# A change to a kernel

A Trainium2 kernel in Tile. Each change is traced through the code before it is run; then its result is given, and at the end why.

## The inputs

From the reference program:

~~~python
D_MODEL = 1024
BATCH = 1
SEQ = 256
DEPTH = 1
CHUNK = 64
SB_BLOCK = 128
SB_HEADS = 8
SB_HEAD_DIM = 64
SB_WIDTH = SB_HEADS * SB_HEAD_DIM
RET_HEADS = 8
RET_QK_DIM = 64
RET_V_DIM = 128
RET_QK_WIDTH = RET_HEADS * RET_QK_DIM
RET_V_WIDTH = RET_HEADS * RET_V_DIM
IN_COLS = 3 * SB_WIDTH + 2 * RET_QK_WIDTH + 2 * RET_V_WIDTH
N_BRANCHES = 2
ROPE_BASE = 10000.0
N_GROUPS = 4
EXPERTS_PER_GROUP = 4
N_EXPERTS = N_GROUPS * EXPERTS_PER_GROUP
TOP_K_IN_GROUP = 2
D_FF_EXPERT = 512
EPS = 1e-6
DEPTH_2 = 2
CTX_LEN = 256
GRID_W = 64
HEAD_DIM = 64
N_MOD = 9
D_FF = 2816
NEG_INF = -1e30
NA_HEADS = 4
NA_WIN_H_MAX = 8
NA_WIN_W = 16
NA_QCB = 16
NA_KCB = 32
NA_WIDTH = NA_HEADS * HEAD_DIM
POOL_WINDOWS = (2, 4, 8, 16)
POOL_GROUPS = 4
POOL_WIDTH = 256
POOL_GC = POOL_WIDTH // POOL_GROUPS
GQA_Q_HEADS = 8
GQA_KV_HEADS = 2
GQA_GROUP = GQA_Q_HEADS // GQA_KV_HEADS
GQA_QB = 128
GQA_Q_WIDTH = GQA_Q_HEADS * HEAD_DIM
GQA_KV_WIDTH = GQA_KV_HEADS * HEAD_DIM
ROPE_THETA = 10000.0
def setup_inputs(seed=0):
    out = dict(first_inputs(seed))
    for name, value in second_inputs(seed + 1).items():
        if name != "x":
            out[name + "_2"] = value
    return out
def setup_inputs(seed=0):
    import zlib
    import numpy as np
    out = dict(_drawn_inputs(seed))
    spreads = {}
    factors = {'b_gate': 4.472,
     'ret_norm_g': 8.0,
     'b_group_router': 8.0,
     'b_expert_router': 4.138,
     'norm_final_g': 2.752,
     'na_rpb_2': 21.489,
     'q_norm_g_2': 8.0,
     'k_norm_g_2': 8.0,
     'norm_ffn_g': 2.675}
    for name, (base, spread) in spreads.items():
        noise = np.random.default_rng([zlib.crc32(name.encode()), seed]).standard_normal(out[name].shape)
        drawn = base * np.exp(spread * noise) if base else spread * noise
        out[name] = __import__('jax').numpy.asarray(drawn.astype(out[name].dtype))
    for name, factor in factors.items():
        out[name] = (out[name] * factor).astype(out[name].dtype)
    return out
~~~

## The kernel

This version passes the check below. Parts that the changes do not touch are left out, as marked.

~~~python
from contextlib import ExitStack
import numpy as np
import concourse.bass as bass
import concourse.tile as tile
from concourse import mybir
F32 = mybir.dt.float32
F32R = mybir.dt.float32r
I32 = mybir.dt.int32
AF = mybir.ActivationFunctionType
ALU = mybir.AluOpType
AX = mybir.AxisListType
PSUM = bass.MemoryType.PSUM
D = 1024
KD = 8
S = 256
T2 = 512
EPS = 1e-6
# ... lines 18 to 27 left out
def shape_constants():
# ... lines 29 to 33 left out
    ones = np.ones((128, 128), f4)
# ... lines 35 to 67 left out
    for h in range(8):
        lg = np.log1p(-(2.0 ** (-5.0 - h)))
        s_, t_ = p[:, None], p[None, :]
        same = (s_ // 64) == (t_ // 64)
# ... lines 72 to 75 left out
    pc = np.zeros((128, 2, 256), f4)
    for j in range(2):
        for m in range(128):
            w = (2, 4, 8, 16)[j * 2 + m // 64]
            lo = np.clip(t - w // 2, 0, 256)
            hi = np.clip(t - w // 2 + w, 0, 256)
# ... lines 82 to 84 left out
    c0 = np.clip(qc - 8, 0, 48)
# ... lines 86 to 92 left out
    before = (p[:, None] < p[None, :]).astype(f4)
# ... lines 94 to 101 left out
    slot = np.tile(np.arange(64, dtype=f4), (128, 1))
# ... lines 103 to 109 left out
def vec_rows(inputs):
    rows = []
# ... lines 112 to 116 left out
    return np.ascontiguousarray(np.concatenate(rows, axis=0))
class Stop(Exception):
    pass
def body(tc, I, out, probe=None):
# ... lines 121 to 126 left out
    for _ in main:
        for _ in range(n):
            if next(side, None) is None:
                break
    for _ in side:
        pass
class Builder:
    def __init__(self, tc, I, out, ctx, probe):
        self.tc, self.I, self.out, self.ctx, self.probe = tc, I, out, ctx, probe
        self.nc = tc.nc
        self.const = self.pool("const", 1)
        self.raw = self.pool("raw", 3)
        self.scr = self.pool("scr", 7)
        self.ps = self.pool("ps", 1, space=PSUM)
        self.raw_more, self.raw_loop, self.raw_n = None, None, 0
    def pool(self, name, bufs, **k):
        return self.ctx.enter_context(self.tc.tile_pool(name=name, bufs=bufs, **k))
    def sub(self, name, bufs):
        return self.tc.tile_pool(name=name, bufs=bufs, reuse_waits="tile")
    def mm(self, name="mm"):
        return self.ps.tile([128, 512], F32, tag="mm", name=name, bufs=4)
    def a2(self, name="a2"):
        return self.ps.tile([128, 2, 512], F32, tag="a2", name=name, bufs=2)
    def s512(self, name="sc"):
        return self.scr.tile([128, 512], F32, tag="s", name=name)
    def small(self, shape, name, dt=F32):
        return self.scr.tile(shape, dt, tag="sm_" + name, name=name, bufs=2)
    def dump(self, name, ap):
        if self.probe and name == self.probe[0]:
            self.nc.sync.dma_start(self.probe[1], ap)
            raise Stop
# ... lines 158 to 164 left out
        return p.tile([128, 2048], F32, tag="raw", name="raw")
# ... lines 166 to 169 left out
    def rows(self, w, r0, k, c0, cols):
        return self.load(w[r0:r0 + 128 * k, c0:c0 + cols].rearrange("(k p) c -> p k c", p=128), k, cols)
# ... lines 172 to 179 left out
    def split_a(self, hi, lo, src):
        self.nc.scalar.activation(hi, src, AF.Copy)
        self.nc.vector.tensor_tensor(lo, src, hi.bitcast(F32), ALU.subtract)
# ... lines 183 to 185 left out
        mm = self.nc.tensor.matmul
# ... lines 187 to 193 left out
    def proj(self, w, r0, k, c0, ntile, act, n, cons):
        for c in range(0, ntile, 2):
            v = self.rows(w, r0, k, c0 + c * 128, 256)
            for i in range(2):
# ... lines 198 to 201 left out
                yield True
    def rsqrt(self, v, n, name):
        V = self.nc.vector
        sh = self.small([128, n], name + "_i", I32)
        V.tensor_scalar(sh, v.bitcast(I32), 1, None, ALU.logical_shift_right)
        y = self.small([128, n], name + "_y", I32)
        V.tensor_scalar(y, sh, -1.0, float(0x5F3759DF), ALU.mult, ALU.add)
        y = y.bitcast(F32)
        a = self.small([128, n], f"{name}_a")
        for it in range(3):
            V.tensor_tensor(a, y, y, ALU.mult)
            V.tensor_tensor(a, a, v, ALU.mult)
            V.tensor_scalar(a, a, -0.5, 1.5, ALU.mult, ALU.add)
            V.tensor_tensor(y, y, a, ALU.mult)
        return y
    def sumsq(self, v, ss, col, scale=None):
        nc = self.nc
        acc = None
        for j in range(KD):
            sq = self.s512("sq")[:, :S]
            hs = self.h[:, j, v * S:(v + 1) * S]
            if scale is None:
                nc.scalar.activation(sq, hs, AF.Square)
            else:
                nc.scalar.activation(sq, hs, AF.Square, scale=scale(j))
            if acc is None:
                acc = sq
            else:
                a2 = self.s512("sqa")[:, :S]
                nc.vector.tensor_tensor(a2, acc, sq, ALU.add)
                acc = a2
        for t in range(2):
            nc.tensor.matmul(ss[:, col + t:col + t + 1], acc[:, t * 128:(t + 1) * 128], self.ones[:, 0:1],
                             start=True, stop=True)
    def spread(self, r, name):
        n = r.shape[-1]
        rb = self.mm(name)
        for t in range(n):
            self.nc.tensor.transpose(rb[:, t * 128:(t + 1) * 128], r[:, t:t + 1].to_broadcast([128, 128]),
                                     self.ident)
        return rb[:, :n * 128]
    def rstd(self, v, name):
        ss = self.mm("ss")
        self.sumsq(v, ss, 0)
        m = self.small([128, 2], "nv")
        self.nc.vector.tensor_scalar(m, ss[:, :2], 1.0 / D, EPS, ALU.mult, ALU.add)
        return self.rsqrt(m, 2, "nr")
    def apply(self, v, rb, A, B, full=None):
        nc = self.nc
        sl = slice(v * S, (v + 1) * S)
        for j in range(KD):
            t = full[:, j, :] if full is not None else self.s512("xt")[:, :S]
            nc.vector.scalar_tensor_tensor(t, self.h[:, j, sl], A(j), rb, ALU.mult, ALU.mult)
            hi, lo = self.xH[:, j, sl], self.xL[:, j, sl]
            if full is not None:
                continue
            if B is None:
                self.split_a(hi, lo, t)
            else:
                nc.scalar.activation(hi, t, AF.Identity, bias=B(j))
                nc.vector.scalar_tensor_tensor(lo, t, B(j), hi.bitcast(F32), ALU.add, ALU.subtract)
    def norm2(self, l, n, v):
        rb = self.spread(self.rstd(v, "n2"), "rb")
        self.apply(v, rb, lambda j: self.amod[:, l, n, j, v:v + 1],
                   lambda j: self.mods[:, l, 3 * n * 8 + j, v:v + 1])
    def setup(self):
        nc, I = self.nc, self.I
        C = self.const
        sqc = C.tile([128, 896], F32, name="sqc")
        nc.scalar.dma_start(sqc[:, :256], I["k_sq"][:, :256])
        nc.gpsimd.dma_start(sqc[:, 256:], I["k_sq"][:, 256:])
        self.ident, self.ones, self.tri, self.perm1, self.perm2, self.flip, self.before = (
            sqc[:, i * 128:(i + 1) * 128] for i in range(7))
        self.h = C.tile([128, KD, T2], F32, name="h")
        self.xH = C.tile([128, KD, T2], F32R, name="xH")
        self.xL = C.tile([128, KD, T2], F32R, name="xL")
        self.load_tokens(I["x"], 0)
        self.vectors()
        k = C.tile([128, 136], F32, name="ksmall")
        nc.gpsimd.dma_start(k, I["k_small"])
        self.nam, self.bl2, self.rank4 = k[:, :64], k[:, 64:66], k[:, 66:70]
        self.sel2, self.slot = k[:, 70:72], k[:, 72:136]
        self.sT = C.tile([128, KD, 32], F32, name="sT")
# ... lines 285 to 290 stand in the diff
    def load_tokens(self, src, c0):
        nc = self.nc
        for t in range(2):
            for q in range(2):
                xt = self.s512("xt")
                nc.sync.dma_start(xt, src[0, t * 128:(t + 1) * 128, q * 512:(q + 1) * 512])
                p = self.mm("xp")
                for j in range(4):
                    nc.tensor.transpose(p[:, j * 128:(j + 1) * 128], xt[:, j * 128:(j + 1) * 128], self.ident)
                nc.vector.tensor_copy(self.h[:, q * 4:q * 4 + 4, c0 + t * 128:c0 + (t + 1) * 128],
                                      p.rearrange("p (j t) -> p j t", j=4))
    def vectors(self):
        nc, I, C = self.nc, self.I, self.const
        rows = self.s512("vrows")[:, :128]
        nc.scalar.dma_start(rows, I["vec_rows"])
        brow = self.s512("brow")[:72, :256].rearrange("p (l c) -> p l c", l=2)
        nc.scalar.dma_start(brow, I["b_ada_2"].rearrange("l (r c) -> r l c", c=128))
        self.voff, pos = {}, 0
        for name, n in VECS:
            self.voff[name] = pos
            pos += n
        self.vT = C.tile([128, 128], F32, name="vT")
        p = self.mm("vp")
        nc.tensor.transpose(p[:, :128], rows, self.ident)
        nc.vector.tensor_copy(self.vT, p[:, :128])
        self.bT = C.tile([128, 2, 72], F32, name="bT")
        p = self.mm("bp")
        for l in range(2):
            nc.tensor.transpose(p[:, l * 72:(l + 1) * 72], brow[:, l, :], self.ident[:72, :72])
        nc.vector.tensor_copy(self.bT, p[:, :144].rearrange("p (l j) -> p l j", l=2))
    def vec(self, name, j, n=1):
        o = self.voff[name] + j
        return self.vT[:, o:o + n]
    def ada(self, l, c):
        nc = self.nc
        ps = self.mm("ada_ps")
        for kh in range(2):
            w = self.rows(self.I["w_ada_2"][l], kh * 512, 4, c * 512, 512)
            for g in range(4):
                nc.tensor.matmul(ps[g * 32:(g + 1) * 32, :], self.sT[:, kh * 4 + g, :], w[:, g, :],
                                 start=(kh == 0), stop=(kh == 1))
        sb = self.s512("ada_s")
        nc.vector.tensor_copy(sb, ps)
        pt = self.mm("ada_t")
        for q in range(4):
            nc.tensor.matmul(pt[:, q * 2:q * 2 + 2], sb[:, q * 128:(q + 1) * 128], self.sel2,
                             start=True, stop=True)
        nc.vector.tensor_tensor(self.mods[:, l, c * 4:c * 4 + 4, :],
                                pt[:, :8].rearrange("p (q v) -> p q v", v=2),
                                self.bT[:, l, c * 4:c * 4 + 4, None].to_broadcast([128, 4, 2]), ALU.add)
        if c % 6 == 5:
            n = c // 6
            for v in range(2):
                nc.vector.scalar_tensor_tensor(
                    self.amod[:, l, n, :, v], self.mods[:, l, (3 * n + 1) * 8:(3 * n + 2) * 8, v], 1.0,
                    self.vec("ng", (l * 3 + n) * 8, 8), ALU.add, ALU.mult)
            nc.vector.tensor_scalar(self.gmod[:, l, n], self.mods[:, l, (3 * n + 2) * 8:(3 * n + 3) * 8, :],
                                    1.0 if n == 1 else 0.5, None, ALU.mult)
    def adas(self, l, cs):
        for c in cs:
            self.ada(l, c)
            yield True
    def ffn(self, l, n, up, dn, vs, side, after):
        nc = self.nc
        N = 256 * len(vs)
        full = slice(0, N)
        half = lambda v: slice(v * S, (v + 1) * S)
        with self.sub("hid", 8) as hp, self.sub("rawf", 4) as self.raw_more:
            f0 = 0
            for pi, nf in enumerate(PARTS):
                hid = []
                for c in range(nf // 2):
                    c0 = (f0 + 2 * c) * 128
                    va = self.rows(up, 0, KD, c0, 256)
                    vb = self.rows(up, 0, KD, NFF * 128 + c0, 256)
                    todo = []
                    for i in range(2):
                        cs = slice(i * 128, (i + 1) * 128)
                        p = self.a2("pab")
                        todo.append((self.split_w(va[:, :, cs]), p[:, 0, :]))
                        todo.append((self.split_w(vb[:, :, cs]), p[:, 1, :]))
# ... lines 372 to 377 left out
                        else:
                            for w, o in todo:
                                self.gemm(o[:, full], w, self.xact(full))
                        for z in range(0, len(todo), 2):
                            pa, pb = todo[z][1][:, full], todo[z + 1][1][:, full]
                            s = self.s512("fs")[:, full]
                            nc.scalar.activation(s, pa, AF.Silu)
                            t = self.s512("ft")[:, full]
                            nc.vector.tensor_tensor(t, s, pb, ALU.mult)
                            hH = hp.tile([128, N], F32R, tag="hH", name="hH")
                            hL = hp.tile([128, N], F32R, tag="hL", name="hL")
                            self.split_a(hH, hL, t)
                            hid.append((hH, hL))
# ... lines 391 to 402 left out
                else:
# ... lines 404 to 406 left out
                    for v in sorted(vs):
                        for d in range(KD):
                            cs = slice(d % 2 * 128, d % 2 * 128 + 128)
# ... lines 410 to 426 left out
    def block1(self):
        nc, I = self.nc, self.I
        w_in = I["w_in"][0]
        rb = self.spread(self.rstd(0, "n1"), "rb")
        self.apply(0, rb, lambda j: self.vec("mix", j), None)
        act = self.xact(slice(0, S))
        drain = lambda g: [None for _ in g]
# ... lines 434 to 436 left out
        with self.sub("wsp1", 4) as self.wsp, self.sub("b1", 1) as P:
# ... lines 438 to 455 left out
            def rcons(dst):
                def f(t, p):
                    s = self.s512("rs")[:, :S]
                    nc.scalar.activation(s, p, AF.Copy)
                    pp = self.mm("rp")[:, :S]
# ... lines 461 to 466 left out
            with self.sub("sb", 1) as Q, self.sub("sbw", 2) as W:
# ... lines 468 to 475 left out
                drain(self.proj(w_in, 0, KD, 0, 4, act, S, cp(q, 0.125)))
                drain(self.proj(w_in, 0, KD, 512, 4, act, S, cp(kt, 1.0)))
                drain(self.proj(w_in, 0, KD, 1024, 4, act, S, vcons(v)))
# ... lines 479 to 517 left out
                def sb():
                    st1, st2 = {}, {}
                    for i in range(6):
                        if i < 4:
                            st1[i] = sb1(i)
                            yield True
                        if 0 <= i - 1 < 4:
                            st2[i - 1] = sb2(*st1.pop(i - 1))
                            yield True
                        if 0 <= i - 2 < 4:
                            sb3(i - 2, st2.pop(i - 2))
                            yield True
                main = chain(self.proj(w_in, 0, KD, 1536, 4, act, S, rcons(rq)),
                             self.proj(w_in, 0, KD, 2048, 4, act, S, rcons(rk)),
                             self.proj(w_in, 0, KD, 2560, 8, act, S, vcons(rv)),
                             self.proj(w_in, 0, KD, 3584, 8, act, S,
                                       lambda t, p: nc.vector.tensor_copy(rg[:, t, :], p)))
                def both():
                    for i, z in enumerate(main):
                        if i % 4 == 3:
                            self.ada(0, i // 4)
                        yield z
                weave(both(), sb(), 1)
            with self.sub("rt", 1) as G, self.sub("rtw", 2) as W:
                gates = G.tile([128, 16, S], F32, name="gates")
                ys = G.tile([128, 8, S], F32, name="ys")
                hs = [slice(0, 64), slice(64, 128)]
                def ret():
                    ss = self.mm("yss")
                    prev = None
                    for hp in range(5):
                        st = None
                        if hp < 4:
                            sc = self.a2("rsc")
# ... lines 552 to 557 left out
                            st = W.tile([128, 2, 384], F32, name="st")
# ... lines 559 to 561 left out
                            yield True
                        if prev is not None:
                            g = hp - 1
                            y = self.mm("ry")
                            for a in range(2):
                                vs = slice((2 * g + a) * 128, (2 * g + a + 1) * 128)
# ... lines 568 to 572 left out
                            yv = ys[:, 2 * g:2 * g + 2, :]
                            nc.vector.tensor_copy(yv, y.rearrange("p (a t) -> p a t", a=2))
                            sq = self.s512("ysq")
                            nc.scalar.activation(sq, yv.rearrange("p a t -> p (a t)"), AF.Square)
                            for t in range(4):
                                c = g * 4 + t
                                nc.tensor.matmul(ss[:, c:c + 1], sq[:, t * 128:(t + 1) * 128],
                                                 self.ones[:, 0:1], start=True, stop=True)
                            yield True
                        prev = st
                    vv = self.small([128, 16], "yv")
                    nc.vector.tensor_scalar(vv, ss[:, :16], 1.0 / 128, EPS, ALU.mult, ALU.add)
                    r = self.rsqrt(vv, 16, "yr")
                    for h in range(8):
                        nc.scalar.activation(rg[:, h, :], rg[:, h, :], AF.Silu)
                    yield True
                    for hp in range(4):
                        rbp = self.spread(r[:, 4 * hp:4 * hp + 4], "yrb")
                        yv = ys[:, 2 * hp:2 * hp + 2, :]
                        nc.vector.tensor_tensor(yv, yv, rbp.rearrange("p (a t) -> p a t", a=2), ALU.mult)
                        for a in range(2):
                            h = 2 * hp + a
                            nc.vector.scalar_tensor_tensor(ys[:, h, :], ys[:, h, :], self.vec("ret", h),
                                                           rg[:, h, :], ALU.mult, ALU.mult)
                            self.split_a(yrH[:, h, :], yrL[:, h, :], ys[:, h, :])
                        yield True
                main = chain(
                    self.proj(I["w_gate"][0], 0, KD, 0, 16, act, S,
                              lambda t, p: nc.vector.tensor_scalar(gates[:, t, :], p, self.vec("bg", t), None,
                                                                   ALU.add)),
                    self.sbout(gates, lambda k: (ysH[:, k, :], ysL[:, k, :])))
                weave(main, ret(), 1)
                mH, mL = self.xH[:, :, :S], self.xL[:, :, :S]
                def mcons(t, p):
                    s = self.s512("ms")[:, :S]
                    nc.vector.tensor_tensor(s, p, gates[:, 8 + t, :], ALU.mult)
                    nc.vector.tensor_tensor(s, gates[:, t, :], s, ALU.add)
                    self.split_a(mH[:, t, :], mL[:, t, :], s)
                drain(self.proj(I["w_ret_out"][0], 0, KD, 0, 8, lambda k: (yrH[:, k, :], yrL[:, k, :]), S, mcons))
                def hcons(t, p):
                    hs = self.h[:, t, :S]
                    nc.vector.tensor_tensor(hs, hs, p, ALU.add)
                drain(self.proj(I["w_out"][0], 0, KD, 0, 8, lambda k: (mH[:, k, :], mL[:, k, :]), S, hcons))
        self.dump("h1", self.h[:, :, :S])
    def sbout(self, gates, act):
        nc = self.nc
        gv = gates.rearrange("p t s -> p (t s)")
        for i in range(4):
            nc.scalar.activation(gv[:, i * 1024:(i + 1) * 1024], gv[:, i * 1024:(i + 1) * 1024], AF.Sigmoid)
        yield from self.proj(self.I["w_sb_out"][0], 0, 4, 0, 8, act, S,
                             lambda t, p: nc.vector.tensor_tensor(gates[:, t, :], p, gates[:, t, :], ALU.mult))
# ... lines 624 to 767 stand in the diff
        ss = self.mm("ss2")
        self.sumsq(0, ss, 0)
        self.sumsq(0, ss, 2, lambda j: self.vec("fin1", j))
        m = self.small([128, 2], "nv")
        V.tensor_scalar(m, ss[:, 0:2], 1.0 / D, EPS, ALU.mult, ALU.add)
        r1 = self.rsqrt(m, 2, "nr")
        m2 = self.small([128, 2], "nv2")
        V.tensor_tensor(m2, r1, r1, ALU.mult)
        V.tensor_tensor(m2, m2, ss[:, 2:4], ALU.mult)
        V.tensor_scalar(m2, m2, 1.0 / D, EPS, ALU.mult, ALU.add)
        r2 = self.rsqrt(m2, 2, "nr2")
        r = self.small([128, 4], "nr12")
        V.tensor_tensor(r[:, 0:2], r1, r2, ALU.mult)
        V.tensor_copy(r[:, 2:4], r1)
        rb = self.spread(r, "rb")
        am = self.small([128, KD], "am")
        V.tensor_tensor(am, self.amod[:, 0, 0, :, 0], self.vec("fin1", 0, 8), ALU.mult)
        self.apply(0, rb[:, :S], lambda j: am[:, j:j + 1], lambda j: self.mods[:, 0, j, 0:1])
        for j in range(KD):
# ... lines 787 to 802 stand in the diff
            m = A([128, 2, 1], name + "m")
# ... lines 804 to 836 stand in the diff
        V.reciprocal(g1, dn)
        g2 = A([128, 2, 1], "g2")
# ... lines 839 to 857 stand in the diff
        w_in = I["w_in_2"][l]
        NX = 512 if full else 256
        with self.sub("mx", 1) as P, self.sub("mxw", 2) as W:
            rot = P.tile([128, 512], F32, name="rot2")
            nc.gpsimd.dma_start(rot, I["k_rot"][:, 512:])
            cos, sin = rot[:, :256], rot[:, 256:]
            pcn = P.tile([128, 2, 256], F32, name="pcn")
            nc.gpsimd.dma_start(pcn, I["k_pool"].rearrange("p (j t) -> p j t", j=2))
            bias = P.tile([128, 2, 4, 256], F32, name="bias")
            rp = I["na_rpb_2"]
            for qt in range(2):
                for half in range(2):
                    qr = 2 * qt + half
                    for hh in range(4):
                        off = rp.offset + ((l * 4 + hh) * 15 + 7 - qr) * 31 - 48
                        nc.gpsimd.dma_start(
                            bias[half * 64:half * 64 + 64, qt, hh, :].rearrange("p (r c) -> p r c", r=4),
                            bass.AP(tensor=rp.tensor, offset=off, ap=[[1, 64], [31, 4], [1, 64]]))
            bv = bias.rearrange("p a b (r c) -> p (a b r) c", c=64)
            nc.gpsimd.tensor_tensor(bv, bv, self.nam[:, None, :].to_broadcast([128, 32, 64]), ALU.add)
# ... lines 878 to 891 left out
            ss = self.a2("qss").rearrange("p a b -> p (a b)")
            g8 = P.tile([128, 1], F32, name="g8")
            nc.vector.tensor_scalar(g8, self.vec("qn", l), 0.125, None, ALU.mult)
            def cons(ct, p):
                n = p.shape[-1]
                if ct < 2:
                    nc.scalar.activation(qa[:, ct, :n], p, AF.Copy, scale=0.125)
                elif ct < 4:
                    nc.scalar.activation(ka[:, ct - 2, :n], p, AF.Copy)
# ... lines 901 to 904 left out
                elif ct < 8:
                    m = n // 256
                    nc.scalar.activation(ub[:, ct - 6, :m, 8:264],
                                         p.rearrange("p (m t) -> p m t", m=m), AF.Copy)
                else:
# ... lines 910 to 913 left out
                    for tt in range(n // 128):
                        c = (t * 4 + tt) * 2
                        nc.tensor.matmul(ss[:, c:c + 2], sq[:, tt * 128:(tt + 1) * 128], self.bl2,
                                         start=True, stop=True)
            def width(ct):
                return 512 if (full or ct in (2, 3, 4, 5, 12, 13)) else 256
            def weights(c):
                v = self.rows(w_in, 0, KD, c * 256, 256)
                return [self.split_w(v[:, :, i * 128:(i + 1) * 128]) for i in range(2)]
            first = []
            for c in (6, 4):
                for i, w in enumerate(weights(c)):
                    first.append((2 * c + i, w, self.mm("pj")))
            for v in range(2):
                sl = slice(v * S, (v + 1) * S)
# ... lines 929 to 933 left out
            def rest():
                for c in (5, 0, 1, 2, 3):
                    for i, w in enumerate(weights(c)):
# ... lines 937 to 939 left out
                        self.gemm(p, w, self.xact(slice(0, n)))
                        cons(ct, p)
                        yield True
            def side():
                yield from self.qk_norm(l, ss, qc, k2, g8, cos, sin, full, P)
                yield from self.attend(1, qc, k2, vc, None, oF, full, W)
# ... lines 946 to 950 left out
            for _ in self.attend(0, qa, ka, va, bias, oF, full, W):
                pass
            for t in range(4):
                self.split_a(self.xH[:, 4 + t, :NX], self.xL[:, 4 + t, :NX], oF[:, t, :NX])
            for v in range(NX // S):
                for _ in self.proj(I["w_out_2"][l], 0, KD, 0, 8, self.xact(slice(v * S, (v + 1) * S)), S,
                                   lambda t, p: self.residual(p, t, l, 1, v)):
                    pass
                self.norm2(l, 2, v)
        self.dump(f"m_{l}", self.h)
    def qk_norm(self, l, ss, qc, k2, g8, cos, sin, full, P):
# ... lines 962 to 973 left out
        for t in (4, 0, 1, 2, 3):
# ... lines 975 to 985 left out
            pp = self.mm("qpp")[:, :256]
# ... lines 987 to 1000 left out
    def attend(self, kind, q, k, v, bias, oF, full, W):
        nc = self.nc
        mm = nc.tensor.matmul
# ... lines 1004 to 1008 left out
        def scores(hp, qt):
# ... lines 1010 to 1031 left out
            mx = W.tile([128, 4], F32, name="mx", bufs=3)[:, :n]
# ... lines 1033 to 1087 left out
    def pool_mix(self, l, ub, pcn, pw, NX):
        nc = self.nc
        G = nc.gpsimd
        m = NX // 256
        for j in range(2):
            y = self.s512("py")[:, :NX]
            for v in range(m):
# ... lines 1095 to 1098 left out
                lo = 64 if j == 0 else 0
# ... lines 1100 to 1107 left out
                yv = y[:, v * 256:(v + 1) * 256]
# ... lines 1109 to 1131 left out
    def run(self):
        I = self.I
# ... lines 1134 to 1157 left out
def kernel(**inputs):
# ... lines 1159 to 1162 left out
    I = {}
    for name, a in arrays.items():
        I[name] = nc.dram_tensor(name, a.shape, mybir.dt.from_np(a.dtype), kind="ExternalInput").ap()
# ... lines 1166 to 1170 left out
~~~

## The check

Each version is built for the chip and then run in the instruction-level simulator with its race detector on. The run must end, and the outputs must be finite and agree with the reference within bounds. A version can fail by a data race, a semaphore race, a deadlock, NaN or inf, wrong values, a read of memory that it has not written, or a refusal by the build. The simulator fills memory that was never written with NaN and refuses most reads of bytes that still belong to an earlier tile. Tile gives a tile its slot at its first write; tiles of one tag take their slots in the order in which the code first writes them, while other ready work may be reordered; a deadlock over slots is found when the kernel is built.

## Change 1, to the kernel above

~~~diff
--- before.py
+++ after.py
@@ -285,6 +285,13 @@
         nc.vector.memset(self.sT, 0.0)
         for v in range(2):
             nc.scalar.activation(self.sT[:, :, v], self.vec("c", v * 8, 8), AF.Silu)
+        self.wr = C.tile([128, KD, 20], F32, name="wr")
+        nc.gpsimd.dma_start(self.wr[:, :, 0:4], I["w_group_router"][0].rearrange("(k p) c -> p k c", p=128))
+        nc.gpsimd.dma_start(self.wr[:, :, 4:20], I["w_expert_router"][0].rearrange("(k p) c -> p k c", p=128))
+        self.br = C.tile([128, 20], F32, name="br")
+        for ap, c0, n in ((I["b_group_router"], 0, 4), (I["b_expert_router"], 4, 16)):
+            nc.gpsimd.dma_start(self.br[:, c0:c0 + n],
+                                bass.AP(tensor=ap.tensor, offset=ap.offset, ap=[[0, 128], [1, n]]))
         self.mods = C.tile([128, 2, 72, 2], F32, name="mods")
         self.amod = C.tile([128, 2, 3, KD, 2], F32, name="amod")
         self.gmod = C.tile([128, 2, 3, KD, 2], F32, name="gmod")
@@ -624,144 +631,167 @@
     def moe(self):
         nc, I = self.nc, self.I
         V = nc.vector
-        with self.sub("rawm", 4) as self.raw_more, self.sub("moe", 1) as P, self.sub("moew", 2) as W:
-            wr = P.tile([128, KD, 20], F32, name="wr")
-            nc.gpsimd.dma_start(wr[:, :, 0:4], I["w_group_router"][0].rearrange("(k p) c -> p k c", p=128))
-            nc.gpsimd.dma_start(wr[:, :, 4:20], I["w_expert_router"][0].rearrange("(k p) c -> p k c", p=128))
-            br = P.tile([128, 20], F32, name="br")
-            for ap, c0, n in ((I["b_group_router"], 0, 4), (I["b_expert_router"], 4, 16)):
-                nc.gpsimd.dma_start(br[:, c0:c0 + n],
-                                    bass.AP(tensor=ap.tensor, offset=ap.offset, ap=[[0, 128], [1, n]]))
-            hn = P.tile([128, KD, S], F32, name="hn")
-            rb = self.spread(self.rstd(0, "n1b"), "rb")
-            self.apply(0, rb, lambda j: self.vec("ffn", j), None, full=hn)
+        with self.sub("rawm", 4) as self.raw_more, self.sub("moe", 1) as P, self.sub("moew", 1) as W:
+            hg = P.tile([128, KD, S], F32, name="hg")
+            ss = self.mm("ss")
+            self.sumsq(0, ss, 0)
+            for j in range(KD):
+                V.tensor_scalar(hg[:, j, :], self.h[:, j, :S], self.vec("ffn", j), None, ALU.mult)
+            m = self.small([128, 2], "nv")
+            V.tensor_scalar(m, ss[:, :2], 1.0 / D, EPS, ALU.mult, ALU.add)
+            rs = self.rsqrt(m, 2, "nr")
             lg = self.mm("lg")
             for t in range(2):
                 for k in range(KD):
-                    nc.tensor.matmul(lg[:, t * 20:t * 20 + 20], hn[:, k, t * 128:(t + 1) * 128], wr[:, k, :],
-                                     start=(k == 0), stop=(k == KD - 1))
-            comb, sel = self.route(lg, br, P)
-            self.load_tokens(I["ctx_2"], 256)
-            self.norm2(0, 0, 1)
+                    nc.tensor.matmul(lg[:, t * 20:t * 20 + 20], hg[:, k, t * 128:(t + 1) * 128],
+                                     self.wr[:, k, :], start=(k == 0), stop=(k == KD - 1))
+            comb, sel = self.route(lg, rs, P)
             pp = self.mm("pos")
             nc.tensor.matmul(pp[:, 0:16], self.before, sel[:, 0, :], start=True, stop=True)
             nc.tensor.matmul(pp[:, 16:32], self.before, sel[:, 1, :], start=True, stop=False)
             nc.tensor.matmul(pp[:, 16:32], self.ones, sel[:, 0, :], start=False, stop=True)
+            for t in range(2):
+                nc.tensor.matmul(pp[:, 32:48], self.ones, sel[:, t, :], start=(t == 0), stop=(t == 1))
+            mc = P.tile([128, 1], F32, name="mc")
+            V.tensor_reduce(mc, pp[:, 32:48], AX.X, ALU.max)
+            mi = P.tile([128, 1], I32, name="mi")
+            V.tensor_scalar(mi, mc, -1.0, None, ALU.add)
+            V.tensor_scalar(mi, mi, 6, None, ALU.logical_shift_right)
             pos = P.tile([128, 2, 16], F32, name="pos")
             V.scalar_tensor_tensor(pos, pp[:, :32].rearrange("p (t e) -> p t e", t=2), 1.0, sel,
                                    ALU.add, ALU.mult)
             V.tensor_scalar(pos, pos, -1.0, None, ALU.add)
-            cnt = self.mm("cnt")
+            hH = [P.tile([128, 1024], F32R, name=f"hnH{t}") for t in range(2)]
+            hL = [P.tile([128, 1024], F32R, name=f"hnL{t}") for t in range(2)]
             for t in range(2):
-                nc.tensor.matmul(cnt[:, 0:16], self.ones, sel[:, t, :], start=(t == 0), stop=(t == 1))
-            mc = P.tile([128, 1], F32, name="mc")
-            V.tensor_reduce(mc, cnt[:, 0:16], AX.X, ALU.max)
-            mi = P.tile([128, 1], I32, name="mi")
-            V.tensor_scalar(mi, mc, -1.0, None, ALU.add)
-            V.tensor_scalar(mi, mi, 6, None, ALU.logical_shift_right)
+                for q in range(2):
+                    p = self.a2("hnt")[:, 0, :] if q else self.mm("hnt")
+                    for j in range(4):
+                        nc.tensor.transpose(p[:, j * 128:(j + 1) * 128],
+                                            hg[:, q * 4 + j, t * 128:(t + 1) * 128], self.ident)
+                    hi, lo = hH[t][:, q * 512:(q + 1) * 512], hL[t][:, q * 512:(q + 1) * 512]
+                    nc.scalar.activation(hi, p, AF.Copy, scale=rs[:, t:t + 1])
+                    V.scalar_tensor_tensor(lo, p, rs[:, t:t + 1], hi.bitcast(F32), ALU.mult, ALU.subtract)
+            self.gates_of_route()
             more = nc.values_load(mi[0:1, 0:1], min_val=0, max_val=3)
+            order = [(p, c) for p in range(8) for c in range(12)]
+            ready = {pc: self.expert_chunk(*pc) for pc in order[:7]}
             pos2 = P.tile([128, 2, 16], F32, name="pos2")
             V.tensor_copy(pos2, pos)
-            with self.sub("rawo", 2) as self.raw_loop, self.tc.For_i(0, more, 1):
+            with self.sub("rawo", 1) as self.raw_loop, self.tc.For_i(0, more, 1):
                 V.tensor_scalar(pos2, pos2, -64.0, None, ALU.add)
-                self.experts(pos2, comb, hn, P, W)
+                for _ in self.experts(pos2, comb, hH, hL, P, W, {}):
+                    pass
             self.raw_loop = None
-            self.experts(pos, comb, hn, P, W)
-            self.dump("h2", self.h[:, :, :S])
+            for p in self.experts(pos, comb, hH, hL, P, W, ready):
+                if p == 2:
+                    self.load_tokens(I["ctx_2"], 256)
+                    self.norm2(0, 0, 1)
             self.raw_more = None
         self.after_moe()
-    def experts(self, pos, comb, hn, P, W):
+    def expert_chunk(self, p, c):
+        I = self.I
+        e = 2 * p + c % 2
+        if c < 8:
+            return self.rows(I[("w_exp_gate", "w_exp_up")[c // 4]][0, e], c // 2 % 2 * 512, 4, 0, 512)
+        return self.rows(I["w_exp_down"][0, e], (c - 8) // 2 * 256, 2, 0, 1024)
+    def experts(self, pos, comb, hH, hL, P, W, ready):
         nc, I = self.nc, self.I
         V = nc.vector
-        hH = [W.tile([128, 1024], F32R, tag="yH", name="hnH") for _ in range(2)]
-        hL = [W.tile([128, 1024], F32R, tag="yL", name="hnL") for _ in range(2)]
-        for t in range(2):
-            for q in range(2):
-                p = self.mm("hnt")
-                for j in range(4):
-                    nc.tensor.transpose(p[:, j * 128:(j + 1) * 128],
-                                        hn[:, q * 4 + j, t * 128:(t + 1) * 128], self.ident)
-                self.split_a(hH[t][:, q * 512:(q + 1) * 512], hL[t][:, q * 512:(q + 1) * 512], p)
+        mm = nc.tensor.matmul
         G = self.xH[:, :, :S].rearrange("p (t k) s -> p t k s", t=2)
         GT = self.xL[:, :, :S]
-        for t in range(2):
-            V.tensor_tensor(G[:, t].rearrange("p k (e s) -> p k e s", s=64),
-                            self.slot[:, None, None, :].to_broadcast([128, 4, 4, 64]),
-                            pos[:, t].rearrange("p (k e) -> p k e", k=4)[:, :, :, None].to_broadcast(
-                                [128, 4, 4, 64]), ALU.is_equal)
         xg = P.tile([128, KD, 1024], F32, name="xg")
-        for k in range(KD):
-            p = self.a2("xgp")
-            cs = slice(k * 128, (k + 1) * 128)
-            for n in range(2):
-                gs = [G[:, t, 2 * n:2 * n + 2, :] for t in range(2)]
-                o = p[:, n, :].rearrange("p (k s) -> p k s", k=2)
-                nc.tensor.matmul(o, hH[0][:, cs], gs[0], start=True, stop=False)
-                nc.tensor.matmul(o, hL[0][:, cs], gs[0], start=False, stop=False)
-                nc.tensor.matmul(o, hH[1][:, cs], gs[1], start=False, stop=False)
-                nc.tensor.matmul(o, hL[1][:, cs], gs[1], start=False, stop=True)
-            nc.scalar.activation(xg[:, k, :512], p[:, 0, :], AF.Copy)
-            V.tensor_copy(xg[:, k, 512:], p[:, 1, :])
+        def chunk(p, c):
+            w = ready.pop((p, c), None)
+            return w if w is not None else self.expert_chunk(p, c)
+        def gather(n):
+            for t in range(2):
+                V.tensor_tensor(G[:, t, 2 * n:2 * n + 2].rearrange("p k (e s) -> p k e s", s=64),
+                                self.slot[:, None, None, :].to_broadcast([128, 2, 4, 64]),
+                                pos[:, t, 8 * n:8 * n + 8].rearrange("p (k e) -> p k e", k=2)[
+                                    :, :, :, None].to_broadcast([128, 2, 4, 64]), ALU.is_equal)
+            gs = [G[:, t, 2 * n:2 * n + 2, :] for t in range(2)]
+            for k in range(KD):
+                p = self.mm("xgp")
+                cs = slice(k * 128, (k + 1) * 128)
+                o = p.rearrange("p (k s) -> p k s", k=2)
+                mm(o, hH[0][:, cs], gs[0], start=True, stop=False)
+                mm(o, hL[0][:, cs], gs[0], start=False, stop=False)
+                mm(o, hH[1][:, cs], gs[1], start=False, stop=False)
+                mm(o, hL[1][:, cs], gs[1], start=False, stop=True)
+                if k % 2:
+                    nc.scalar.activation(xg[:, k, n * 512:(n + 1) * 512], p, AF.Copy)
+                else:
+                    V.tensor_copy(xg[:, k, n * 512:(n + 1) * 512], p)
         gf = lambda t, p, a=0, n=128: G[:, t, p // 2, p % 2 * 128 + a:p % 2 * 128 + a + n].bitcast(F32)
-        gp = self.mm("gsp")
-        for p in range(8):
-            for a in range(2):
-                for t in range(2):
-                    e = 2 * p + a
-                    nc.tensor.matmul(gp[a * 64:a * 64 + 64, p:p + 1], gf(t, p, a * 64, 64),
-                                     comb[:, t, e:e + 1], start=(t == 0), stop=(t == 1))
         gs = P.tile([128, 8], F32, name="gs")
-        V.tensor_copy(gs, gp[:, :8])
-        for p2 in range(4):
-            pt = self.mm("gtp")
-            for i in range(2):
-                for t in range(2):
-                    nc.tensor.transpose(pt[:, (i * 2 + t) * 128:(i * 2 + t + 1) * 128], gf(t, 2 * p2 + i),
-                                        self.ident)
-            nc.scalar.activation(GT[:, 2 * p2:2 * p2 + 2, :], pt.rearrange("p (i s) -> p i s", i=2), AF.Copy)
+        def slot_gates(n):
+            gp = self.mm("gsp")
+            for p in range(4 * n, 4 * n + 4):
+                for a in range(2):
+                    for t in range(2):
+                        e = 2 * p + a
+                        mm(gp[a * 64:a * 64 + 64, p:p + 1], gf(t, p, a * 64, 64), comb[:, t, e:e + 1],
+                           start=(t == 0), stop=(t == 1))
+            V.tensor_copy(gs[:, 4 * n:4 * n + 4], gp[:, 4 * n:4 * n + 4])
+            for p2 in range(2 * n, 2 * n + 2):
+                pt = self.mm("gtp")
+                for i in range(2):
+                    for t in range(2):
+                        nc.tensor.transpose(pt[:, (i * 2 + t) * 128:(i * 2 + t + 1) * 128],
+                                            gf(t, 2 * p2 + i), self.ident)
+                nc.scalar.activation(GT[:, 2 * p2:2 * p2 + 2, :], pt.rearrange("p (i s) -> p i s", i=2), AF.Copy)
+        both = ((0,), (1,)) if self.raw_loop is not None else ((0, 1),)
+        gather(0)
         for p in range(8):
             es = (2 * p, 2 * p + 1)
             pr = self.a2("egu")
-            for m, nm in enumerate(("w_exp_gate", "w_exp_up")):
+            for m in range(2):
                 for kh in range(2):
-                    w = [self.rows(I[nm][0, e], kh * 512, 4, 0, 512) for e in es]
-                    for kk in range(4):
-                        for a in range(2):
-                            nc.tensor.matmul(pr[a * 64:a * 64 + 64, m, :],
-                                             xg[:, kh * 4 + kk, es[a] * 64:es[a] * 64 + 64], w[a][:, kk, :],
-                                             start=(kh == 0 and kk == 0), stop=(kh == 1 and kk == 3))
+                    for aa in both:
+                        w = {a: chunk(p, m * 4 + kh * 2 + a) for a in aa}
+                        for kk in range(4):
+                            for a in aa:
+                                mm(pr[a * 64:a * 64 + 64, m, :],
+                                   xg[:, kh * 4 + kk, es[a] * 64:es[a] * 64 + 64], w[a][:, kk, :],
+                                   start=(kh == 0 and kk == 0), stop=(kh == 1 and kk == 3))
+            if p % 4 == 0:
+                slot_gates(p // 4)
+            if p == 1:
+                gather(1)
             s = self.s512("es")
             nc.scalar.activation(s, pr[:, 0, :], AF.Silu)
             V.scalar_tensor_tensor(s, s, gs[:, p:p + 1], pr[:, 1, :], ALU.mult, ALU.mult)
             pt = self.mm("ept")
             for f in range(4):
                 nc.tensor.transpose(pt[:, f * 128:(f + 1) * 128], s[:, f * 128:(f + 1) * 128], self.ident)
-            hT = W.tile([128, 4, 128], F32, name="hT")
+            hT = W.tile([128, 4, 128], F32, name="hT", bufs=2)
             V.tensor_copy(hT, pt.rearrange("p (f s) -> p f s", f=4))
             y = self.a2("ey")
             for fh in range(2):
-                w = [self.rows(I["w_exp_down"][0, e], fh * 256, 2, 0, 1024) for e in es]
-                for ff in range(2):
-                    f = fh * 2 + ff
-                    for n in range(2):
-                        for a in range(2):
-                            nc.tensor.matmul(y[a * 64:a * 64 + 64, n, :], hT[:, f, a * 64:a * 64 + 64],
-                                             w[a][:, ff, n * 512:(n + 1) * 512], start=(f == 0), stop=(f == 3))
-            yH = W.tile([128, 1024], F32R, tag="yH", name="yH")
-            yL = W.tile([128, 1024], F32R, tag="yL", name="yL")
-            yv = y.rearrange("p n c -> p (n c)")
+                for aa in both:
+                    w = {a: chunk(p, 8 + fh * 2 + a) for a in aa}
+                    for ff in range(2):
+                        f = fh * 2 + ff
+                        for n in range(2):
+                            for a in aa:
+                                mm(y[a * 64:a * 64 + 64, n, :], hT[:, f, a * 64:a * 64 + 64],
+                                   w[a][:, ff, n * 512:(n + 1) * 512], start=(f == 0), stop=(f == 3))
+            yH = W.tile([128, 1024], F32R, name="yH")
+            yL = W.tile([128, 1024], F32R, name="yL")
             for n in range(2):
-                self.split_a(yH[:, n * 512:(n + 1) * 512], yL[:, n * 512:(n + 1) * 512],
-                             yv[:, n * 512:(n + 1) * 512])
+                self.split_a(yH[:, n * 512:(n + 1) * 512], yL[:, n * 512:(n + 1) * 512], y[:, n, :])
             for i in range(4):
                 o = self.mm("eo")
                 for dd in range(2):
                     cs = slice((2 * i + dd) * 128, (2 * i + dd + 1) * 128)
                     os_ = o[:, dd * 256:(dd + 1) * 256]
-                    nc.tensor.matmul(os_, yH[:, cs], GT[:, p, :], start=True, stop=False)
-                    nc.tensor.matmul(os_, yL[:, cs], GT[:, p, :], start=False, stop=True)
+                    mm(os_, yH[:, cs], GT[:, p, :], start=True, stop=False)
+                    mm(os_, yL[:, cs], GT[:, p, :], start=False, stop=True)
                 hs = self.h[:, 2 * i:2 * i + 2, :S]
                 V.tensor_tensor(hs, hs, o.rearrange("p (d s) -> p d s", d=2), ALU.add)
+            yield p
     def after_moe(self):
         nc = self.nc
         V = nc.vector
@@ -787,16 +817,19 @@
             hs = self.h[:, j, :S]
             V.scalar_tensor_tensor(hs, hs, self.vec("fin1", j), rb[:, S:], ALU.mult, ALU.mult)
         self.dump("x2", self.h[:, :, :S])
-    def route(self, lg, br, P):
+    def route(self, lg, rs, P):
         nc = self.nc
         V = nc.vector
         A = lambda shape, name: P.tile(shape, F32, name="rt_" + name)
         L = A([128, 2, 20], "L")
-        V.tensor_tensor(L, lg[:, :40].rearrange("p (t c) -> p t c", t=2),
-                        br[:, None, :].to_broadcast([128, 2, 20]), ALU.add)
+        for t in range(2):
+            V.scalar_tensor_tensor(L[:, t, :], lg[:, t * 20:t * 20 + 20], rs[:, t:t + 1], self.br,
+                                   ALU.mult, ALU.add)
         gl = L[:, :, 0:4]
         rk = self.rank4[:, None, :].to_broadcast([128, 2, 4])
-        def onehot(x, mx, name):
+        def onehot(x, name):
+            mx = A([128, 2, 1], name + "x")
+            V.tensor_reduce(mx, x, AX.X, ALU.max)
             e = A([128, 2, 4], name + "e")
             V.tensor_tensor(e, x, mx.to_broadcast([128, 2, 4]), ALU.is_equal)
             V.tensor_tensor(e, e, rk, ALU.mult)
@@ -804,33 +837,43 @@
             V.tensor_reduce(m, e, AX.X, ALU.max)
             o = A([128, 2, 4], name + "o")
             V.tensor_tensor(o, e, m.to_broadcast([128, 2, 4]), ALU.is_equal)
-            return o
-        gm = A([128, 2, 1], "gm")
-        V.tensor_reduce(gm, gl, AX.X, ALU.max)
-        og = onehot(gl, gm, "g")
-        d = A([128, 2, 4], "d")
-        V.tensor_tensor(d, gl, gm.to_broadcast([128, 2, 4]), ALU.subtract)
-        nc.scalar.activation(d, d, AF.Exp)
-        den = A([128, 2, 1], "den")
-        V.tensor_reduce(den, d, AX.X, ALU.add)
-        pg = A([128, 2, 1], "pg")
-        V.reciprocal(pg, den)
+            return mx, o
+        gm, og = onehot(gl, "g")
         el = A([128, 2, 4, 4], "el")
         V.tensor_tensor(el, L[:, :, 4:20].rearrange("p t (g e) -> p t e g", g=4),
                         og[:, :, None, :].to_broadcast([128, 2, 4, 4]), ALU.mult)
         ig = A([128, 2, 4], "ig")
         V.tensor_reduce(ig, el, AX.X, ALU.add)
-        m1 = A([128, 2, 1], "m1")
-        V.tensor_reduce(m1, ig, AX.X, ALU.max)
-        o1 = onehot(ig, m1, "1")
+        m1, o1 = onehot(ig, "1")
         ig2 = A([128, 2, 4], "ig2")
         V.scalar_tensor_tensor(ig2, o1, -3.0e38, ig, ALU.mult, ALU.add)
-        m2 = A([128, 2, 1], "m2")
-        V.tensor_reduce(m2, ig2, AX.X, ALU.max)
-        o2 = onehot(ig2, m2, "2")
+        m2, o2 = onehot(ig2, "2")
+        o12 = A([128, 2, 4], "o12")
+        V.tensor_tensor(o12, o1, o2, ALU.add)
+        comb = A([128, 2, 16], "comb")
+        sel = A([128, 2, 16], "sel")
+        def spread(dst, o):
+            for t in range(2):
+                V.tensor_tensor(dst[:, t].rearrange("p (g e) -> p g e", g=4),
+                                og[:, t, :, None].to_broadcast([128, 4, 4]),
+                                o[:, t, None, :].to_broadcast([128, 4, 4]), ALU.mult)
+        spread(sel, o12)
+        self.route_gates = (gl, gm, m1, m2, o1, o2, comb, spread, A)
+        return comb, sel
+    def gates_of_route(self):
+        nc = self.nc
+        V = nc.vector
+        gl, gm, m1, m2, o1, o2, comb, spread, A = self.route_gates
+        d = A([128, 2, 4], "d")
+        V.tensor_tensor(d, gl, gm.to_broadcast([128, 2, 4]), ALU.subtract)
         e2 = A([128, 2, 1], "e2")
         V.tensor_tensor(e2, m2, m1, ALU.subtract)
+        nc.scalar.activation(d, d, AF.Exp)
         nc.scalar.activation(e2, e2, AF.Exp)
+        den = A([128, 2, 1], "den")
+        V.tensor_reduce(den, d, AX.X, ALU.add)
+        pg = A([128, 2, 1], "pg")
+        V.reciprocal(pg, den)
         dn = A([128, 2, 1], "dn")
         V.tensor_scalar(dn, e2, 1.0, None, ALU.add)
         g1 = A([128, 2, 1], "g1")
@@ -839,19 +882,10 @@
         V.tensor_tensor(g2, e2, g1, ALU.mult)
         V.tensor_tensor(g1, g1, pg, ALU.mult)
         V.tensor_tensor(g2, g2, pg, ALU.mult)
-        o12 = A([128, 2, 4], "o12")
-        V.tensor_tensor(o12, o1, o2, ALU.add)
         V.tensor_tensor(o1, o1, g1.to_broadcast([128, 2, 4]), ALU.mult)
         V.tensor_tensor(o2, o2, g2.to_broadcast([128, 2, 4]), ALU.mult)
         V.tensor_tensor(o1, o1, o2, ALU.add)
-        comb = A([128, 2, 16], "comb")
-        sel = A([128, 2, 16], "sel")
-        for dst, o in ((comb, o1), (sel, o12)):
-            for t in range(2):
-                V.tensor_tensor(dst[:, t].rearrange("p (g e) -> p g e", g=4),
-                                og[:, t, :, None].to_broadcast([128, 4, 4]),
-                                o[:, t, None, :].to_broadcast([128, 4, 4]), ALU.mult)
-        return comb, sel
+        spread(comb, o1)
     def mix(self, l):
         nc, I = self.nc, self.I
         full = l == 0
~~~

### Trace

1. The diff, hunk by hunk.
- setup: `wr` [128,8,20] and `br` [128,20] move from pool `moe` to `const`, same GpSimd DMAs.
- moe: `hn` becomes `hg` (unnormalised); `rs` scales the logits and the transposes; counts move into `pp[:, 32:48]`; `hH`/`hL` become four P tiles written once; `moew` goes from 2 bufs to 1, `rawo` from 2 to 1; seven weight chunks (`ready`) are loaded before the `For_i`; `load_tokens` and `norm2(0, 0, 1)` move into the final `experts` pass at p == 2.
- experts: a generator; `gather(n)` and `slot_gates(n)` split G, GT, `xg`, `gs` in halves; `both` loads one chunk at a time inside the loop.
- route: takes `rs`, returns `comb` unwritten; the gate arithmetic moves to `gates_of_route`.

2. New names and their first writers. `self.wr`, `self.br`: columns 0:4 and 4:20 are written in setup and read in moe. `hg[:, j, :]`: written for j = 0..7 before the `lg` matmuls. `comb`: written by `spread(comb, o1)` in `gates_of_route`, first read in `slot_gates(0)`, later. `spread(sel, o12)` precedes the overwriting of `o1` and `o2`. Tags `rt_gx`, `rt_1x`, `rt_2x` are distinct, so `gm`, `m1`, `m2` survive.

3. Algebra. Old logits: (h·g·r)ᵀW + b. `lg` has tokens on partitions, and `rs[:, t]` is per token of tile t (from `ss[:, col + t]`), so `lg * rs + br` is equal. The transposed `p` also has tokens on partitions: `hi = p * rs` on ScalarE, `lo = p * rs - hi` on VectorE with one PSUM tensor input and an SBUF pointer scalar, which is legal. Does `rs` (tag `sm_nr_y`, bufs=2) get overwritten? Its last read is in the `hH`/`hL` block; the next `rsqrt(..., "nr")` comes at p == 2 and takes the other slot.

4. Bank `pp`. Four groups run in program order on one bank: columns 0:16 (one matmul), 16:32 (two), 32:48 (two, start at t == 0). Does a later start damage an open group? The Trainium skill, "PSUM — Partial Sum Buffer", states that the first-matmul flag clears the bank's written-bits, not data. Each group has ended before the next starts, so 0:32 keep their values for `pos`. Closed.

5. PSUM slots before the loop. Tag `mm` (4 slots): ss, lg, pos, hnt (t=0, q=0), then hnt (t=1, q=0) as fifth needs `ss`, read long before. Tag `a2` takes two tiles. All are read before `For_i`; none is held across it.

6. Halved gather, with indices. `gather(0)`: `G[:, t, 0:2]`, 2×4 experts × 64 slots from `pos[:, t, 0:8]`, writes `xg[:, k, 0:512]` for experts 0..7. `gather(1)` at p == 1: experts 8..15, `xg[:, k, 512:1024]`. Pair p = 3 reads columns 384:512; p = 4 reads 512:640, after `gather(1)`; p = 7 reads 896:1024. The old split used the same 2n:2n+2. `slot_gates(0)` at p = 0 reads `G[:, t, p // 2]` for p = 0..3, k = 0, 1, and writes `gs[:, 0:4]` and `GT[:, 0:4]` before their reads in the same trip. `slot_gates(1)` at p = 4 reads k = 2, 3. In `gp`, each a-group (partitions 0:64, 64:128) finishes t = 0, 1 before the next start.

7. `expert_chunk`. c = m·4 + kh·2 + a: c // 4 = m, c // 2 % 2 = kh, c % 2 = a. c = 6 gives up, rows 512:1024, expert 2p. c = 11 gives fh = 1, a = 1, down rows 256:512, expert 2p+1. Correct.

8. `both = ((0,), (1,))` with `rawo` at one slot. Each chunk is consumed by four matmuls before the next load, so one slot suffices. Groups a = 0 and a = 1 share a bank but lie in quadrants 0–1 and 2–3, so the start of a = 1 leaves the bits of a = 0 set for kh = 1. For `y`, n selects the bank. No overwrite.

9. Seven `ready` chunks held across the loop. `raw` has 3 slots and `rawm` 4: seven exactly. The lines choosing the pool (158 to 169) are left out, so the split of seven consecutive loads cannot be traced. The body loads while `self.raw_loop` is set and passes `{}`, leaving `ready` intact. After the loop, chunks 0..6 are popped in order; chunk 7 is loaded alongside chunk 6 and needs one slot, which chunks 0..5 free through matmuls written earlier. On the printed lines there is no cycle.

10. `moew` at one buffer. `yH` of pair p+1 waits for the `eo` matmuls of pair p, all written earlier. `hH`/`hL` no longer share that tag, so no slot is held against it. `hT` keeps two slots. `mm` in pair 0: gsp, two gtp, ept, four eo, each read right after its write.

11. Moved context load. `load_tokens(..., 256)` writes `h[:, :, 256:512]`; `norm2(0, 0, 1)` writes `xH`, `xL` columns 256:512. G and GT use `[:, :, :S]`, and the residual `h[:, .., :S]`: disjoint. At the yield no `mm`, `a2` or `s` tile is open. `amod[:, 0, 0]` comes from `ada(0, 5)`: block1's `main` yields 4+4+8+8 = 24 times, so i = 23 gives c = 5. Apart from `norm2(0, 0, 1)` itself, the first reader of the context half lies after `moe`.

12. SBUF per partition. Old: `hn` 8 KiB, `xg` 32, `yH`/`yL` 2×2×4 = 16, `hT` 4, `rawo` 16: 76 KiB. New: `hg` 8, `xg` 32, `hH`/`hL` 16, `yH`/`yL` 8, `hT` 4, `rawo` 8: 76 KiB. `wr` and `br` (640 + 80 bytes) merely change pool here, and add that much to every other phase; those totals cannot be formed from the printed lines.

13. Removed and neighbouring work. The dropped `apply(..., full=hn)` wrote neither `xH` nor `xL` (`continue`). The dropped `dump` is a probe. No explicit semaphore goes with either; Tile derives the waits. `values_load(mi)` follows both writes of `mi`. With zero trips, `xg`, `gs`, G and GT are all rewritten by the final pass before their reads. ScalarE and VectorE reading the same `p` are ordered through `hi`.

14. Weighing. No printed line yields a wrong index, an unwritten read or a broken accumulation. Two risks stay possible, neither shown: a slot deadlock at build from seven prefetched chunks filling exactly 3 + 4 slots, and 720 more bytes in `const` during a tight phase. The riskiest new access is `ready` living across `For_i`; it is closed by the body drawing on `self.raw_loop` with `{}`, and by `ready.pop` releasing chunks in load order afterwards. The version is forecast to pass.

Verdict before the run: it passes the check (chance of passing: 66 in 100).

### Result

The version passed the check.

## Why change 1 passed

A near version deadlocked:

~~~text
DeadlockException: Deadlock detected!
Tile raw_3376 (needed by I-3377, InstDMACopy from kernel.py::168) is waiting for a slot of tag 'raw' (without tag= or offset=, a tile's tag is its name) of pool 'rawo' (bufs=1); all of that tag's slots are held by raw_3374.
If the tiles on a line above must be live at the same time, raise bufs= for their tag or give some of them another tag.
  line 1198, in kernel: with tile.TileContext(nc) as tc:
~~~

From that version to this one:

~~~diff
--- before.py
+++ after.py
@@ -743,4 +743,5 @@
                                             gf(t, 2 * p2 + i), self.ident)
                 nc.scalar.activation(GT[:, 2 * p2:2 * p2 + 2, :], pt.rearrange("p (i s) -> p i s", i=2), AF.Copy)
+        both = ((0,), (1,)) if self.raw_loop is not None else ((0, 1),)
         gather(0)
         for p in range(8):
@@ -749,10 +750,11 @@
             for m in range(2):
                 for kh in range(2):
-                    w = [chunk(p, m * 4 + kh * 2 + a) for a in range(2)]
-                    for kk in range(4):
-                        for a in range(2):
-                            mm(pr[a * 64:a * 64 + 64, m, :],
-                               xg[:, kh * 4 + kk, es[a] * 64:es[a] * 64 + 64], w[a][:, kk, :],
-                               start=(kh == 0 and kk == 0), stop=(kh == 1 and kk == 3))
+                    for aa in both:
+                        w = {a: chunk(p, m * 4 + kh * 2 + a) for a in aa}
+                        for kk in range(4):
+                            for a in aa:
+                                mm(pr[a * 64:a * 64 + 64, m, :],
+                                   xg[:, kh * 4 + kk, es[a] * 64:es[a] * 64 + 64], w[a][:, kk, :],
+                                   start=(kh == 0 and kk == 0), stop=(kh == 1 and kk == 3))
             if p % 4 == 0:
                 slot_gates(p // 4)
@@ -769,11 +771,12 @@
             y = self.a2("ey")
             for fh in range(2):
-                w = [chunk(p, 8 + fh * 2 + a) for a in range(2)]
-                for ff in range(2):
-                    f = fh * 2 + ff
-                    for n in range(2):
-                        for a in range(2):
-                            mm(y[a * 64:a * 64 + 64, n, :], hT[:, f, a * 64:a * 64 + 64],
-                               w[a][:, ff, n * 512:(n + 1) * 512], start=(f == 0), stop=(f == 3))
+                for aa in both:
+                    w = {a: chunk(p, 8 + fh * 2 + a) for a in aa}
+                    for ff in range(2):
+                        f = fh * 2 + ff
+                        for n in range(2):
+                            for a in aa:
+                                mm(y[a * 64:a * 64 + 64, n, :], hT[:, f, a * 64:a * 64 + 64],
+                                   w[a][:, ff, n * 512:(n + 1) * 512], start=(f == 0), stop=(f == 3))
             yH = W.tile([128, 1024], F32R, name="yH")
             yL = W.tile([128, 1024], F32R, name="yL")
~~~

The tightest place is pool `rawo`, cut to one slot in `self.sub("rawo", 1) as self.raw_loop`. The rule comes from the message and the code: tiles of one tag that must be live at the same time need as many slots.

In the near version, `w = [chunk(p, m * 4 + kh * 2 + a) for a in range(2)]` loaded two chunks, and the matmuls alternated `w[0]` and `w[1]` inside the `kk` loop. The message has raw_3376 (DMA I-3377) waiting for the only `raw` slot of `rawo`, held by raw_3374; these are likely the a = 1 and a = 0 chunks of the first pair. The a = 0 chunk is last read at kk = 3, behind the a = 1 matmul at kk = 0, which needs the waiting load. Tile found this cycle while building, so no program was produced.

`both = ((0,), (1,)) if self.raw_loop is not None else ((0, 1),)` breaks it: in the loop body each chunk has its four readers written before the next load. After `self.raw_loop = None` pairs remain, but `rawo` is closed; the old kernel's pairs had `self.sub("rawo", 2)`.

The reordered groups use partitions 0:64 and 64:128, different quadrants, which the Trainium skill, "PSUM — Partial Sum Buffer", calls independent. A chip run: not run.

The trace in hindsight. The forecast was right. Step 8 decided it: one chunk and its four matmuls at a time fit the single `rawo` slot, and the near version's deadlock shows that `both` is the protecting line. Step 4 miscounts: bank `pp` holds three groups, not four (columns 0:16, 16:32 and 32:48, five matmuls in all). Its conclusion stands, since each group ends before the next starts.

Step 9 rested on the left-out pool choice for `ready`; step 11's remark on the first reader of the context half and step 12's totals for other phases also rested on left-out lines. The result settles both open doubts of step 14 for the build: seven prefetched chunks over 3 + 4 slots give no slot deadlock, and the 720 added bytes in `const` fit. Step 14 ranked `ready` as the riskiest access, while the shown failure lay at `rawo`.

To carry over. When a change lowers a pool's `bufs`, count the tiles of that tag whose readers are interleaved on one engine: if the last reader of the earlier tile has to stay behind a reader of the later one, as with these matmuls into one bank of one tile, both need a slot at once.
